# A change to a kernel

A Trainium2 kernel in raw Bass. Each change is traced through the code before it is run; then its result is given, and at the end why.

## The inputs

From the reference program:

~~~python
D_MODEL = 1024
BATCH = 1
SEQ = 256
DEPTH = 2
D_MIX = D_MODEL
HEAD_DIM = 64
A_HEADS = 4
A_WIDTH = A_HEADS * HEAD_DIM
A_CHUNK = 128
B_HEADS = 8
B_DK = 64
B_DV = 64
B_WIDTH = B_HEADS * B_DV
B_CONV = 4
B_CHUNK = 64
C_HEADS = 4
C_DK = 32
C_DV = 64
C_KEY = C_HEADS * C_DK
C_WIDTH = C_HEADS * C_DV
C_RANK = 16
C_TAU = 16.0
C_CHUNK = 64
D_FF = 2816
ALPHA = (2.0 * DEPTH) ** 0.25
BETA_INIT = (8.0 * DEPTH) ** -0.25
EPS = 1e-5
SPLITS = (A_WIDTH, A_WIDTH,
          3 * B_WIDTH, B_WIDTH, B_HEADS, B_HEADS,
          C_KEY, C_KEY, C_WIDTH, C_WIDTH, C_RANK)
D_IN = sum(SPLITS)
DEPTH_2 = 1
MIX_WIDTH = D_MODEL
A_WIDTH_2 = MIX_WIDTH // 2
B_WIDTH_2 = MIX_WIDTH - A_WIDTH_2
A_HEADS_2 = A_WIDTH_2 // HEAD_DIM
B_HEADS_2 = B_WIDTH_2 // (2 * HEAD_DIM)
DIL_PATTERNS = ((128, 1), (512, 4), (2048, 16))
BAND_BLOCK = 128
Q_BLOCK = 128
N_EXPERTS = 32
TOP_K = 4
D_FF_2 = D_MODEL
SWIGLU_LIMIT = 7.0
SWIGLU_ALPHA = 1.702
MOE_BLOCK = 128
RMS_EPS = 1e-6
def setup_inputs(seed=0):
    out = dict(first_inputs(seed))
    for name, value in second_inputs(seed + 1).items():
        if name != "x":
            out[name + "_2"] = value
    return out
def setup_inputs(seed=0):
    import zlib
    import numpy as np
    out = dict(_drawn_inputs(seed))
    spreads = {}
    factors = {'sgu_ln_g': 5.6,
     'sgu_ln_b': 8.0,
     'gla_gate_up': 2.705,
     'gla_gate_b': 5.015,
     'gla_norm_g': 2.787,
     'norm1_g_2': 3.433,
     'a_q_norm_g_2': 8.0,
     'a_k_norm_g_2': 8.0,
     'b_q_norm_g_2': 6.852,
     'b_k_norm_g_2': 6.672,
     'lambda_q1_2': 62.232,
     'lambda_k1_2': 200.0,
     'lambda_q2_2': 3.185,
     'diff_norm_g_2': 4.298,
     'b_router_2': 17.279,
     'b_gate_up_2': 38.856,
     'b_down_2': 48.944,
     'norm2_g_2': 2.814}
    for name, (base, spread) in spreads.items():
        noise = np.random.default_rng([zlib.crc32(name.encode()), seed]).standard_normal(out[name].shape)
        drawn = base * np.exp(spread * noise) if base else spread * noise
        out[name] = jnp.asarray(drawn.astype(out[name].dtype))
    for name, factor in factors.items():
        out[name] = (out[name] * factor).astype(out[name].dtype)
    return out
~~~

## The kernel

This version passes the check below. Parts that the changes do not touch are left out, as marked.

~~~python
import math
from contextlib import ExitStack
import concourse.bass as bass
from concourse import mybir
F32 = mybir.dt.float32
ALU = mybir.AluOpType
ACT = mybir.ActivationFunctionType
# ... lines 8 to 14 stand in the diff
PASSES = ((0, 0), (0, 1), (1, 0))
NEVER = -1e30
def ds1(i):
    return bass.ds(i, 1)
class Words:
    def __init__(self, memory, start, end):
        self.memory, self.at, self.end = memory, start, end
    def take(self, n):
        a = self.at
        self.at += n
        assert self.at <= self.end, (self.at, self.end)
        return self.memory[:, a:a + n]
    def rest(self):
        return Words(self.memory, self.at, self.end)
class Chain:
    def __init__(self, engine, sem):
        self.engine, self.sem, self.n = engine, sem, 0
# ... lines 32 to 49 left out
class Chip:
    def __init__(self, nc, D, T):
        self.nc, self.D, self.T = nc, D, T
        self.KD, self.NT = D // P, T // P
        self.words = 53120
        words = 1900 + (2 * self.NT + 2) * D + self.KD * T + RING * SLOT
        at = -(-nc.sbuf_base // 32) * 32
        self.memory = nc.alloc_sbuf_tensor("memory", [P, words], F32)
        self.rounded = nc.alloc_sbuf_tensor_at("memory_rounded", [P, words], F32R, offset=at)
        self.psum = nc.alloc_psum_tensor("banks", [P, 8, 512], F32)
# ... lines 60 to 64 left out
        self.later = w.take(P)
# ... lines 66 to 79 left out
        self.xT = w.take(self.KD * T).rearrange("p (k t) -> p k t", k=self.KD)
# ... lines 81 to 83 left out
        self.tmp = w.take(self.NT * D).rearrange("p (t d) -> p t d", t=self.NT)
# ... lines 85 to 90 left out
        self.once = semaphores(nc, "once", EXTRA)
    def slot(self, n):
        return n % RING
    def arrived(self, pe, n):
        pe.wait_ge(self.full[self.slot(n)], 16 * (n // RING + 1))
    def issue(self, sp, loads, lo, hi):
        for n in range(lo, min(hi, len(loads))):
            if n >= RING:
                sp.wait_ge(self.used, n - RING + 1)
            src = loads[n]
            dst = self.ring[:, self.slot(n), 0:src.shape[1] * src.shape[2]]
            sp.dma_start(dst.rearrange("p (a b) -> p a b", a=src.shape[1]), src)\
              .then_inc(self.full[self.slot(n)], 16)
def fill(chip, bank, n):
    for _ in range(n):
# ... lines 106 to 143 left out
    for tt in range(chip.NT):
# ... lines 145 to 149 left out
def post_norm(chip, s, gamma_beta, y_done, skip, eps, free_bank, between):
    nc, D = chip.nc, chip.D
    H = D // 2
    x, tmp, st, gbT = chip.x, chip.tmp, chip.stats, chip.gbT
# ... lines 154 to 176 left out
        def last_blocks(tt, lo=4, hi=8):
# ... lines 178 to 199 left out
        for tt in range(2):
# ... lines 201 to 238 left out
def ffn_phase(chip, s, spent, l, loads, base, F, FT, gamma_beta, skip, room, b_ada, rows_before, mod_before, on_gpsimd=None, columns=()):
    nc, D, KD, NT = chip.nc, chip.D, chip.KD, chip.NT
    STEPS, C = F // FT, FT // P
    gate, hidden = (chip.tmp[:, i, :].rearrange("p (t n) -> p t n", t=NT)[:, :, 0:FT] for i in range(2))
# ... lines 243 to 248 left out
    psum = chip.psum
# ... lines 250 to 262 left out
    first = range(2, 5)
# ... lines 264 to 276 left out
    with nc.Block() as block:
# ... lines 278 to 294 left out
        def _(pe):
            def gate_up_plain(tt):
                for q in range(2):
# ... lines 298 to 300 left out
                    rows = chip.ring[:, chip.slot(n), :].rearrange("p (k n) -> p k n", k=KD)
# ... lines 302 to 305 left out
            def gate_up(ft, tt):
# ... lines 307 to 310 left out
                for k in range(KD):
                    for xp, wp in PASSES:
                        rows = pairs[:, ft % 2, wp, :, :].rearrange("p q (k n) -> p q k n", k=KD)[:, :, k, :]
# ... lines 314 to 317 left out
            def turn(ft):
                pe.wait_ge(s["hidden"], NT * ft + NT)
                if ft >= 2:
                    pe.wait_ge(s["hidden_low"], ft - 1)
                for tt in range(NT):
                    for c in range(C):
                        j = tt * C + c
                        m = nc.tensor.transpose(psum[:, TURN + ft % 2, j * P:j * P + P],
                                                hidden[:, tt, c * P:c * P + P], chip.ident)
                m.then_inc(s["turned"], 1)
            def product(ft, tt, c, hp, wp, h):
                rows = down_rows[:, ft % 2, wp, :].rearrange("p (c n) -> p c n", c=C)
# ... lines 330 to 337 left out
            def down(ft):
                pe.wait_ge(s["hidden_low"], ft + 1)
                pe.wait_ge(chip.used, base + load_y(ft) + 1)
                last = ft == STEPS - 1
# ... lines 342 to 378 left out
        def _(act):
# ... lines 380 to 391 left out
            for ft in range(STEPS):
                silu(ft, 1)
                tiles = of_step(ft)
# ... lines 395 to 410 left out
        def _(dve):
# ... lines 412 to 425 left out
            def product(ft, tt):
# ... lines 427 to 438 left out
            for ft in range(STEPS):
                product(ft, 1)
                tiles = of_step(ft)
# ... lines 442 to 460 left out
def masks(chip, pool, chain):
    nc = chip.nc
    keep_where = nc.gpsimd.affine_select
    for m in (chip.chunk, chip.chunk_ones, chip.later):
        last = nc.gpsimd.memset(m, 1.0)
    chain(last)
    for m, cols in ((chip.chunk.rearrange("p (c n) -> p c n", c=2), 64), (chip.chunk_ones, P)):
        chain(keep_where(out=m, in_=m, compare_op=ALU.is_ge, fill=0.0, base=0,
                         pattern=[[-64, 2], [0, cols]], channel_multiplier=1))
        chain(keep_where(out=m, in_=m, compare_op=ALU.is_ge, fill=0.0, base=63,
                         pattern=[[64, 2], [0, cols]], channel_multiplier=-1))
    chain(nc.gpsimd.tensor_copy(chip.chunk_col, chip.chunk[:, 0:P:64]))
    chain(keep_where(out=chip.incl, in_=chip.chunk, compare_op=ALU.is_ge, fill=0.0, base=0,
                     pattern=[[1, P]], channel_multiplier=-1))
    chain(keep_where(out=chip.later, in_=chip.chunk, compare_op=ALU.is_gt, fill=0.0, base=0,
                     pattern=[[-1, P]], channel_multiplier=1))
# ... lines 477 to 491 left out
        chain(keep_where(out=m, in_=m, compare_op=ALU.is_ge, fill=0.0, base=0,
                         pattern=[[-2 * half, P // (2 * half)], [0, half]], channel_multiplier=1))
        chain(keep_where(out=m, in_=m, compare_op=ALU.is_ge, fill=0.0, base=half - 1,
                         pattern=[[2 * half, P // (2 * half)], [0, half]], channel_multiplier=-1))
# ... lines 496 to 498 left out
    chain(keep_where(out=m, in_=m, compare_op=ALU.is_ge, fill=0.0, base=0,
                     pattern=[[-32, 4], [0, 64]], channel_multiplier=1))
    chain(keep_where(out=m, in_=m, compare_op=ALU.is_ge, fill=0.0, base=31,
                     pattern=[[32, 4], [0, 64]], channel_multiplier=-1))
def constants(chip, s, x_in, c_in, loads):
    nc, NT = chip.nc, chip.NT
    c_rows = chip.norm_gb[0:8, 0, 0:P]
    with nc.Block() as block:
# ... lines 507 to 535 left out
        def block_of(tt, j):
            return (chip.xT[:, 4 * j:4 * j + 4, tt * P:tt * P + P],
                    chip.psum[:, 2 * tt + j, :].rearrange("p (k n) -> p k n", k=4))
# ... lines 539 to 554 left out
A_W, B_W, C_K, C_V = 256, 512, 128, 256
QKV0, Z0, M0, D_IN = 512, 2048, 2560, 3360
MT = (D_IN - M0) // 2
WIN_TILES = [("tokens", M0, MT), ("tokens", M0 + MT, MT),
# ... lines 559 to 562 left out
H_A, H_Z, H_M = 0, 512, 1024
H_COL = {M0: H_M, M0 + MT: H_M + MT, 0: H_A, Z0: H_Z}
BETA, DECAY, CQ, CK, CV, CR, CG = (H_M + v for v in (0, 8, 16, 144, 272, 528, 784))
# ... lines 566 to 576 left out
    for _, c0, n in WIN_TILES:
# ... lines 578 to 581 left out
def mix_phase(chip, s, spent, l, loads, base, par, gamma_beta, skip, room, rows_before, mod_before):
    nc, D, KD, NT = chip.nc, chip.D, chip.KD, chip.NT
    psum, ident = chip.psum, chip.ident
# ... lines 585 to 620 left out
    S = w.take(512).rearrange("p (b g v) -> p b g v", b=2, g=4)
# ... lines 622 to 627 left out
    rows, parT = w.take(P), w.take(52)
    bpar, gnorm = take3(2, 8), take3(2, 64)
    gate_up, gate_b, glowT = w.take(P), w.take(P), take3(NT, P)
    sp, spa, lg = take3(NT, 136), take3(NT, 136), take3(NT, 136)
# ... lines 632 to 646 left out
    with nc.Block() as block:
# ... lines 648 to 691 left out
        def _(pe):
# ... lines 693 to 746 left out
            def cumulate():
                pe.wait_ge(s["lg"], 1)
                for tt in range(NT):
                    bank = psum[:, 7 - tt, :]
# ... lines 751 to 985 left out
        def _(act):
            copy, func = nc.scalar.copy, nc.scalar.activation
            def evac(n):
                t, half = divmod(n, 2)
                kind, c0, cols = WIN_TILES[t]
# ... lines 991 to 1112 left out
        def _(dve):
# ... lines 1114 to 1173 left out
            def squares(tt):
# ... lines 1175 to 1177 left out
            def gated(tt):
# ... lines 1179 to 1182 left out
                gate = h[:, tt, H_Z:H_Z + 512].rearrange("p (g o v) -> p o g v", g=4, o=2)
                tt_op(gate, gate, split_heads(ob[:, tt, :, :]), ALU.mult).then_inc(s["b_out"], 1)
            def spatial_norm():
                dve.wait_ge(s["sgu_dev"], 1)
                for tt in range(NT):
                    v, st = h[:, tt, A_W:2 * A_W], sgst[:, tt, :]
# ... lines 1189 to 1273 left out
            for tt in range(NT):
# ... lines 1275 to 1277 left out
                gate = h[:, tt, CR:CR + 256].rearrange("p (h v) -> p h v", h=4)
# ... lines 1279 to 1350 left out
NE, TOP = 32, 4
# ... lines 1352 to 1368 left out
        self.acc = w.take(chip.NT * chip.D).rearrange("p (t d) -> p t d", t=chip.NT)
WIDE = 3 * P
N_OUT = 4
UNITS = 24
STEPS = 4
ALL = 2 * STEPS
def gate_up_pair(w_gate_up, e, j):
    return w_gate_up[0:1, ds1(e), 2 * j * P:2 * j * P + 2 * P, :].rearrange("a e (p c) n -> (a e p) (c n)", p=P)
def gate_up_rows(w_gate_up, e, k):
    j, c = divmod(k, 2)
    return gate_up_pair(w_gate_up, e, j)[:, c * SLOT:c * SLOT + SLOT]
def down_quad(w_down, e, j):
    return w_down[0:1, ds1(e), 4 * j * P:4 * j * P + 4 * P, :].rearrange("a e (p c) n -> (a e p) (c n)", p=P)
# ... lines 1382 to 1390 stand in the diff
def attend_loads(chip, w_in, w_out):
    project = [w_in[0:1, half * 4 * P:(half + 1) * 4 * P, t * 512:(t + 1) * 512]
               .rearrange("a (k p) n -> p (a k) n", p=P) for t in range(6) for half in range(2)]
    output = [w_out[0:1, 2 * P * i:2 * P * i + 2 * P, :].rearrange("a (k p) n -> p (a k) n", p=P)
              for i in range(N_OUT)]
    return project, output
SPLIT_WORDS = 4 * SLOT
PARTS_WORDS = SPLIT_WORDS + 2 * SLOT
class AttendRoom:
    def __init__(self, chip, parts, later, words, routed):
# ... lines 1401 to 1403 left out
        self.gate1 = self.b_down = chip.norm_gb[:, 0, :]
        w = Words(words, 0, words.shape[1])
        take3 = lambda a, b: w.take(a * b).rearrange("p (a b) -> p a b", a=a)
        self.proj = take3(chip.NT, 3072)
        self.gatesT = w.take(chip.T)
        at = w.at
# ... lines 1410 to 1415 left out
        last = words[:, at + 2 * SLOT:at + 3 * SLOT]
# ... lines 1417 to 1422 left out
        self.st, self.hst = w.take(32), w.take(192)
        self.wr = take3(8, NE)
        self.br, self.cst = w.take(NE), w.take(NE)
        self.ones, self.before = w.take(P), w.take(P)
        self.gains = w.take(4)
# ... lines 1428 to 1435 stand in the diff
PIECES = ((0, P), (P, WIDE))
def attend_phase(chip, s, spent, routed, room, par, loads, base, n_project, b_down, mod_row, w_gate_up, b_gate_up, w_down, rows_before):
    nc, D, KD, NT = chip.nc, chip.D, chip.KD, chip.NT
    psum, ident = chip.psum, chip.ident
    (norm1, a_q, a_k, b_q, b_k, lq1, lk1, lq2, lk2, diff_g, norm2, w_router, b_router) = par
    proj, st, hst, lam4 = room.proj, room.st, room.hst, room.lam4
# ... lines 1442 to 1447 left out
    squares = chip.tmp.rearrange("p t (k n) -> p (t k) n", k=4)
    halves = [slice(64 * c, 64 * c + 64) for c in range(2)]
# ... lines 1450 to 1455 left out
    o_ss = lambda i: hst[:, 168 + 2 * i:170 + 2 * i]
# ... lines 1457 to 1460 left out
    o_rows = lambda n: proj[:, :, 1536 * (n // STEPS) + P * (n % STEPS):][:, :, 0:P]
    with nc.Block() as block:
        @block.sync
        def _(sp):
# ... lines 1465 to 1480 left out
            for dst, src in small:
                sp.dma_start(dst, src).then_inc(s["small"], 16)
            for dst, src in thin:
                sp.dma_start(dst, src, allow_slow_non_contiguous=True).then_inc(s["small"], 16)
            chip.issue(sp, loads, base + RING, base + RING + 4)
            sp.wait_ge(s["x_final"], NT)
            sp.dma_start(room.gate1, mod_row[0:1, 2 * D:3 * D].to_broadcast([P, D])).then_inc(s["gate1"], 16)
            for r in range(0, P, NE):
                sp.dma_start(bias_raw[r:r + NE, :].rearrange("e (g n) -> e g n", g=2),
                             b_gate_up[0:1, :, :].rearrange("a e (g h n) -> (a e) h g n", g=2, h=2)[:, (r // NE) % 2, :, :])\
# ... lines 1491 to 1515 stand in the diff
            sel = nc.gpsimd.affine_select
            pool.sem_clear(spent)
            nc.gpsimd.iota(room.distance[:, 0:P], pattern=[[-1, P]], base=0, channel_multiplier=1)
# ... lines 1519 to 1547 left out
        def _(pe):
# ... lines 1549 to 1559 left out
            def unit(u):
# ... lines 1561 to 1564 left out
                first = True
                for j in range(2):
# ... lines 1567 to 1569 left out
                    for tt in range(NT):
                        for xp, wp in PASSES:
                            rows = split[:, u % 4, wp, :].rearrange("p (k n) -> p k n", k=2)
# ... lines 1573 to 1576 left out
                            first = False
                m.then_inc(s["split_used"], 1)
            def turn_heads(n):
# ... lines 1580 to 1582 left out
                bank = (4, 6, 0, 2)[n]
# ... lines 1584 to 1587 left out
            def score(n):
# ... lines 1589 to 1594 left out
                if n == 5:
                    pe.wait_ge(s["mixT"], 1)
# ... lines 1597 to 1602 left out
            def turn_w(n):
                if n < STEPS:
                    pe.wait_ge(s["exp"], n + 1)
                else:
                    pe.wait_ge(s["w"], n - STEPS + 1)
# ... lines 1608 to 1611 left out
            def pv(n):
# ... lines 1613 to 1622 left out
                m.then_inc(s["pv"], 1)
            def turn_a():
                pe.wait_ge(s["o"], STEPS)
# ... lines 1626 to 1628 left out
                m.then_inc(s["mix_turned"], 1)
            def turn_b(i):
                pe.wait_ge(s["d_out"], i + 1)
                pe.wait_ge(s["scored"], STEPS + 3 + i % 2)
                if i >= 2:
                    pe.wait_ge(s["mixT"], i)
                for tt in range(NT):
                    m = nc.tensor.transpose(psum[:, pair(STEPS + i) + 1, tt * P:tt * P + P], o_rows(STEPS + i)[:, tt, :], ident)
                m.then_inc(s["mix_turned"], 1)
            def output(k, tts=(0, 1), parts=(0, 1)):
                n = OUT + k // 2
                if tts[0] == 0 or parts == (0,):
                    chip.arrived(pe, n)
                    pe.wait_ge(s["mixT"], 1 if k < STEPS else k - STEPS + 2)
# ... lines 1643 to 1716 left out
            def turn_x(tt, h):
                pe.wait_ge(s["x_new"], 1 if tt == 0 else 2 + h)
# ... lines 1719 to 1737 left out
            logits(1, 1).then_inc(s["r_mm"], 1)
# ... lines 1739 to 1751 left out
        def _(act):
# ... lines 1753 to 1760 left out
            def x_lead(k):
                act.wait_ge(s["ht"], k + 1)
                func(x_parts[:, 0, k, :], chip.xT[:, k, :], ACT.Identity, bias=shift1T[:, k:k + 1]).then_inc(s["x_lead"], 1)
            def evac(t):
                act.wait_ge(s["split_used"], 4 * t + 4)
                bank = 2 * (t % 2)
                copy(proj[:, :, 512 * t:512 * t + 512], psum[:, bank:bank + 2, :]).then_inc(s["evac"], 1)
            def square_heads(n):
                act.wait_ge(s["evac"], (1, 2, 4, 5)[n])
                if n >= 2:
                    act.wait_ge(s["h_ss"], n - 1)
                func(head_squares(n), heads(n), ACT.Square).then_inc(s["sq_heads"], 1)
            def rms_heads(n):
                act.wait_ge(s["h_ss"], n + 1)
                func(head_rms(n), head_ss(n), ACT.Sqrt, bias=chip.eps[:, 2:3], scale=1 / HD).then_inc(s["h_rms"], 1)
            def take_keys(kind):
                act.wait_ge(s["heads_turned"], 2 * kind + 2)
                bank = (6, 2)[kind]
                copy(kT[kind].rearrange("p g (t n) -> p t g n", t=NT),
                     psum[:, bank:bank + 2, :].rearrange("p t (g n) -> p t g n", g=4)).then_inc(s["k_T"], 1)
            def exps(n):
                act.wait_ge(s["t_max"], n + 1)
                for c in range(2):
                    for tt, (a, b) in enumerate(PIECES):
                        i = 2 * c + tt
                        part = t_buf[:, n % 2, c, a:b]
                        m = func(part, part, ACT.Exp, scale=ATT_SCALE, bias=peak(n)[:, i:i + 1],
                                 accum_out=sums(n)[:, i:i + 1])
                m.then_inc(s["exp"], 1)
            def take_w(n):
                act.wait_ge(s["w_turned"], n + 1)
                if n >= 2:
                    act.wait_ge(s["pv"], n - 1)
                src = psum[:, pair(n):pair(n) + (2 if n < STEPS else 1), 0:WIDE]
                copy(wT[:, n % 2, 0:src.shape[1], :], src).then_inc(s["wT"], 1)
            def take_a():
                act.wait_ge(s["mix_turned"], 1)
                copy(chip.xT[:, 0:4, :].rearrange("p k (t n) -> p t k n", t=NT),
                     psum[:, 4:6, :].rearrange("p t (k n) -> p t k n", k=4)).then_inc(s["mixT"], 1)
            def take_b(i):
                act.wait_ge(s["mix_turned"], i + 2)
                copy(chip.xT[:, STEPS + i, :], psum[:, pair(STEPS + i) + 1, 0:chip.T]).then_inc(s["mixT"], 1)
# ... lines 1803 to 1809 stand in the diff
                func(o_rms(i), o_ss(i), ACT.Sqrt, bias=chip.eps[:, 2:3], scale=1 / P).then_inc(s["d_rms"], 1)
            func(squares[:, 0:4, :], chip.xT[:, 0:4, :], ACT.Square).then_inc(s["sq_act"], 1)
            lead(0)
            lead(1)
# ... lines 1814 to 1836 left out
            func(st[:, 20:22], st[:, 22:24], ACT.Exp).then_inc(s["lam_e"], 1)
# ... lines 1838 to 1865 left out
            copy(chip.bias_table[halves[0], :], bias_raw[halves[0], :]).then_inc(s["bias_lead"], 1)
            act.wait_ge(s["bias_lead"], 1)
            copy(chip.bias_low[halves[1], :], bias_raw[halves[1], :]).then_inc(s["bias_lead"], 1)
# ... lines 1869 to 1891 left out
            def first_blocks(tt):
                act.wait_ge(s["x_turned"], 2 * tt + 1)
                for k in range(4):
                    m = func(chip.xT[:, k, tt * P:tt * P + P], psum[:, 4 + 2 * tt, k * P:k * P + P], ACT.Identity,
                             scale=gain2T[:, k:k + 1])
# ... lines 1897 to 1903 stand in the diff
            square(1)
            act.wait_ge(s["n_ss"], 2)
            func(st[:, 2:4], st[:, 0:2], ACT.Sqrt, bias=chip.eps[:, 2:3], scale=1 / D).then_inc(s["n_rms"], 1)
            act.wait_ge(s["rank"], 1)
            for tt in range(NT):
                m = func(routed.gates[:, tt, :], room.logit[:, tt, 0:NE], ACT.Exp, bias=st[:, 10 + tt:11 + tt])
# ... lines 1910 to 1913 left out
        def _(dve):
# ... lines 1915 to 1940 left out
            def small_ones():
                dve.wait_ge(s["small"], 16 * SMALL)
                chain(tt_op(lam4[:, 0:4:2, :], lam4[:, 0:4:2, :], lam4[:, 1:4:2, :], ALU.mult))
                red(st[:, 22:24], lam4[:, 0:4:2, :], AX, ALU.add).then_inc(s["lam"], 1)
# ... lines 1945 to 1962 left out
            def sum_heads(n):
                dve.wait_ge(s["sq_heads"], n + 1)
                red(head_ss(n).rearrange("p (t h) -> p t h", t=NT),
                    head_squares(n).rearrange("p t (h d) -> p t h d", d=HD), AX, ALU.add).then_inc(s["h_ss"], 1)
# ... lines 1967 to 1974 left out
            def take_queries(kind):
                dve.wait_ge(s["heads_turned"], 2 * kind + 1)
                bank = (4, 0)[kind]
# ... lines 1978 to 2009 left out
            def take_o(n):
                dve.wait_ge(s["pv"], n + 1)
                if n < STEPS:
                    chain(recip(sums(n), sums(n)))
                    for tt in range(NT):
                        src = psum[:, pair(n), 0:2 * P].rearrange("p (c t d) -> p c t d", c=2, t=NT)[:, :, tt, :]
# ... lines 2016 to 2028 left out
            tt_op(squares[:, 4:8, :], chip.xT[:, 4:8, :], chip.xT[:, 4:8, :], ALU.mult).then_inc(s["sq_dve"], 1)
# ... lines 2030 to 2117 left out
            norm_o(3)
            dve.wait_ge(s["bias_lead"], 2)
            tt_op(chip.bias_table[halves[1], :], bias_raw[halves[1], :], chip.bias_low[halves[1], :].bitcast(F32), ALU.subtract)
            dve.wait_ge(s["gate1"], 16)
# ... lines 2122 to 2129 stand in the diff
            def last_blocks(tt):
                dve.wait_ge(s["x_turned"], 2 * tt + 2)
                for k in range(4, 8):
                    m = ts(chip.xT[:, k, tt * P:tt * P + P], psum[:, 5 + 2 * tt, (k - 4) * P:(k - 3) * P],
# ... lines 2134 to 2141 left out
            dve.wait_ge(s["r_mm"], 1)
# ... lines 2143 to 2164 left out
CAP = 64
ACC, GATE_BANK, UP_BANK, Y_BANK, SHARED_BANK = 0, 4, 5, 6, 7
EXPERTS = ("gates tables_turned gatesT down_rows xe_low chain picked gu_read g_ready sig gated hidden sel back back_turned back_out gathered rows_out rows_turned xe "
           "turned act ye scat last_half down_bias tables scat_first first_rows last_rows")
def reach(eng, sem, value):
    if not isinstance(value, int) or value > 0:
        eng.wait_ge(sem, value)
def first_experts_loads(w_gate_up):
    return [gate_up_rows(w_gate_up, 0, k).unsqueeze(1) for k in range(RING)]
D_EXPERT = 1024
HALF = D_EXPERT // 2
EXPERT_WORDS = 2 * CAP + 256 + 256 + 3 * HALF + 2 * 8 * CAP + HALF + 3
LATE_WORDS = 2048 + 256 + 256 + 1 + 4 * 1024 + 256 + NE + 1 + 6 * SLOT + 2 * P
# ... lines 2178 to 2193 stand in the diff
        self.bias_row, self.bias = w.take(2048), chip.norm_gb.rearrange("p s d -> p (s d)")
        self.sel = w.take(256).rearrange("p (t n) -> p t n", t=2)
        self.idle = w.take(1)
        self.sig = w.take(1024)
        self.gate, self.up, self.ye = (w.take(1024) for _ in range(3))
        self.selT = w.take(256).rearrange("p (t n) -> p t n", t=2)
        self.rows_of_e = w.take(256).rearrange("p (t n) -> p t n", t=2)
        self.places = w.take(2 * P).rearrange("p (a n) -> p a n", a=2)
        self.xeT, self.actT = chip.xT[:, :, 0:P], chip.xT[:, :, P:2 * P]
        rest = w.take(6 * SLOT).rearrange("p (s n) -> p s n", s=6)
        self.rows = [chip.ring[:, i, :] for i in range(6)] + [rest[:, i, :] for i in range(6)]
# ... lines 2205 to 2211 stand in the diff
def experts_phase(chip, s, spent, base, routed, room, gatesT, b_down_rows, b_down, w_gate_up, b_gate_up, w_down, out):
    nc, D, KD, NT = chip.nc, chip.D, chip.KD, chip.NT
    psum, ident = chip.psum, chip.ident
    G8, D4 = KD, KD // 2
    LAST = NE - 1
    first_turn = lambda e: isinstance(e, int) and e == 0
    outside = lambda e: isinstance(e, int) and e == -1
    CYCLE = 2 * RING
    assert LOADS == CYCLE and CYCLE - G8 == D4
    def number(e, j):
# ... lines 2222 to 2235 stand in the diff
    def slot(e, j):
        i = once(e, j)
        if i is not None:
            return room.once[i]
        p = in_cycle(e, j)[0]
        return chip.ring[:, chip.slot(base + p), :] if p < RING else room.more[p - RING]
    def full(e, j):
        i = once(e, j)
        if i is not None:
            return chip.once[i]
        p = in_cycle(e, j)[0]
        return chip.full[chip.slot(base + p)] if p < RING else chip.more[p - RING]
    def filled(e, j):
        if once(e, j) is not None:
            return 16
        p, turn, beyond = in_cycle(e, j)
# ... lines 2252 to 2258 stand in the diff
        p = in_cycle(e, j)[0]
        if p >= RING:
            return room.double[(p - RING) // 2]
        i = chip.slot(base + p)
        return chip.ring[:, i:i + 2, :].rearrange("p s n -> p (s n)")
# ... lines 2264 to 2270 stand in the diff
        return full(e, j - j % 2), filled(e, j - j % 2)
# ... lines 2272 to 2281 stand in the diff
        return room.xeT if isinstance(e, int) and e == LAST else room.actT
    halves = [slice(CAP * h, CAP * h + CAP) for h in range(2)]
    with nc.Block() as block:
        @block.sync
        def _(sp):
            down_rows = lambda e, k: down_pair(w_down, e, k)
            def load(e, j, src):
                if not isinstance(e, int) or number(e, j) >= CYCLE:
                    sp.wait_ge(chip.used, emptied(e, j))
                sp.dma_start(slot(e, j), src).then_inc(full(e, j), 16)
            def load_both(e, j, src):
                sp.wait_ge(chip.used, emptied(e, j + 1))
                sp.dma_start(both(e, j), src).then_inc(full(e, j), 16)
            def turn(e):
                if isinstance(e, int) and e == LAST:
                    for k in range(G8):
                        load(LAST, k, gate_up_rows(w_gate_up, LAST, k))
                    for k in range(D4):
                        load(LAST, G8 + k, down_rows(LAST - 1, k))
                    return
# ... lines 2302 to 2325 stand in the diff
                load(NE, k, down_rows(LAST, k))
            sp.wait_ge(chip.used, emptied(NE, D4 - 1))
            for c, sem in enumerate((full(NE, D4 - 1), s["last_half"])):
                part = slice(c * D_EXPERT, c * D_EXPERT + D_EXPERT)
                sp.dma_start(slot(NE, D4 - 1)[:, part], down_rows(LAST, D4 - 1)[:, part]).then_inc(sem, 16)
# ... lines 2331 to 2338 left out
        def _(pe):
            mm = nc.tensor.matmul
            def gate_up(e, tiles, between=None, later=None):
                pe.wait_ge(s["xe"], e + 1)
# ... lines 2343 to 2350 left out
                for k in tiles:
                    pe.wait_ge(*landed(e, k))
                    rows = slot(e, k)
# ... lines 2354 to 2361 left out
                    if k == 5 and later:
                        later()
            def down(e, j0, tiles=range(D4), bank=Y_BANK):
                if tiles[0] == 0:
                    pe.wait_ge(s["act"], e)
# ... lines 2367 to 2380 stand in the diff
                return isinstance(e, int) and e == NE and i == D4 - 1
            def turn_back(e):
                pe.wait_ge(s["back"], e)
                pe.wait_ge(s["act"], e)
# ... lines 2385 to 2394 left out
            def turn_rows(e):
# ... lines 2396 to 2399 left out
                for c in range(4):
                    bank = Y_BANK if outside(e) and c >= 2 else SHARED_BANK
# ... lines 2402 to 2414 left out
            def turn_hidden(e):
                pe.wait_ge(s["hidden"], e + 1)
                if isinstance(e, int) and e == LAST:
                    pe.wait_ge(s["back_out"], LAST)
                else:
                    pe.wait_ge(s["xe"], e + 2)
# ... lines 2421 to 2424 left out
            def scatter(e):
                pe.wait_ge(s["ye"], e)
# ... lines 2427 to 2441 left out
            def turn(e):
                gate_up(e, range(AHEAD if isinstance(e, int) and e == 1 else 0, G8), lambda: middle(e))
                turn_rows(e)
                down(e, G8)
                turn_hidden(e)
                scatter(e)
# ... lines 2448 to 2451 left out
            gate_up(0, range(G8), lambda: middle(0), lambda: turn_rows(0))
            add_x(chip, 1, 1)
            fill(chip, Y_BANK, 1)
# ... lines 2455 to 2470 stand in the diff
            turn_hidden(LAST)
            down(LAST, G8, (2, 3))
            down(NE, 0, (0,), GATE_BANK)
            scatter(LAST)
# ... lines 2475 to 2478 left out
        def _(act):
# ... lines 2480 to 2491 left out
            def take_gathered(e):
# ... lines 2493 to 2498 left out
                m.then_inc(s["xe"], 1)
            def sigmoid(e):
                act.wait_ge(s["g_ready"], e + 1)
                nc.scalar.activation(room.sig, room.gate, ACT.Sigmoid, scale=1.702).then_inc(s["sig"], 1)
# ... lines 2503 to 2523 left out
            copy(routed.acc[:, 0, 0:512], psum[:, 0, :]).then_inc(s["first_rows"], 1)
            act.wait_ge(s["scat"], NE)
            copy(routed.acc[:, 1, 0:512], psum[:, 2, :]).then_inc(s["last_rows"], 1)
        @block.vector
        def _(dve):
# ... lines 2529 to 2543 left out
            def weights_of_tokens():
                chain = Chain(dve, s["chain"])
                st = chip.stats
# ... lines 2547 to 2549 left out
                tt_op(routed.gates, routed.gates, each_col(st[:, 40:42], NE), ALU.mult).then_inc(s["gates"], 1)
# ... lines 2551 to 2560 left out
            def pick(e):
                ts(room.pick, room.halves, room.rows[:, ds1(e)], None, ALU.mult).then_inc(s["picked"], 1)
            def activate(e):
                dve.wait_ge(chip.used, taken(e, G8))
                reach(dve, s["turned"], e)
                ts(room.gate, psum[:, GATE_BANK, :], 7.0, None, ALU.min).then_inc(s["g_ready"], 1)
                ts(room.up, psum[:, UP_BANK, :], 7.0, -7.0, ALU.min, ALU.max).then_inc(s["gu_read"], 1)
# ... lines 2568 to 2570 left out
                dve.wait_ge(s["sig"], e + 1)
                tt_op(room.gate, room.gate, room.sig, ALU.mult).then_inc(s["gated"], 1)
# ... lines 2573 to 2576 left out
            def take_down(e, done, bank=Y_BANK):
                dve.wait_ge(chip.used, done)
                reach(dve, s["scat"], e - 1)
                tt_op(room.ye, psum[:, bank, :], gate2, ALU.mult).then_inc(s["ye"], 1)
# ... lines 2581 to 2611 left out
def late_round(chip, s, routed, room, w_gate_up, b_gate_up, w_down, e, half, gate2_row, out):
    nc, D, KD, NT = chip.nc, chip.D, chip.KD, chip.NT
    psum, ident, rows = chip.psum, chip.ident, room.rows
    flat = lambda b, n: psum[:, b:b + n, :].rearrange("p b n -> p (b n)")
    columns = lambda x, k: x.rearrange("p (j n c) -> p j c n", j=KD // 2, c=2)[:, k // 2, k % 2, :]
    with nc.Block() as block:
# ... lines 2618 to 2695 left out
        def _(dve):
# ... lines 2697 to 2719 left out
            for tt in range(NT):
                acc = routed.acc[:, tt, :]
# ... lines 2722 to 2738 left out
def second_half(chip, s_attend, s_first, s_late, routed, par, loads, base, n_project, mod_row, w_gate_up, b_gate_up, w_down, b_down, out, rows_before):
    nc = chip.nc
    with nc.sbuf_tensor("attend_words", [P, ATTEND_WORDS], F32) as words:
        with nc.sbuf_tensor("attend_parts", [P, PARTS_WORDS], F32R) as parts:
            pass
        with nc.sbuf_tensor("attend_later", [P, PARTS_WORDS], F32) as later:
# ... lines 2745 to 2748 left out
    with nc.sbuf_tensor("late_room", [P, LATE_WORDS], F32) as words:
        late_experts(chip, s_late, routed, LateRoom(chip, words), w_gate_up, b_gate_up, w_down, mod_row[0:1, 5 * chip.D:6 * chip.D], out)
FFN_STEP = 256
WIDE_SET, SLIM_SET = 100, 30
# ... lines 2753 to 2757 left out
def build(nc, a, out):
    DEPTH, D, F = a["ffn1_w1"].shape
    T = a["x"].shape[1]
    alpha = (2.0 * DEPTH) ** 0.25
    chip = Chip(nc, D, T)
    wide, slim = semaphores(nc, "wide", WIDE_SET), semaphores(nc, "slim", SLIM_SET)
# ... lines 2764 to 2768 left out
    loads, base = [], []
# ... lines 2770 to 2779 left out
    for l in range(DEPTH):
        def ffn(i, on_gpsimd=None, columns=()):
# ... lines 2782 to 2786 left out
            with nc.sbuf_tensor(f"ffn_room_{l}_{i}", [P, chip.words - chip.fixed], F32R) as room:
# ... lines 2788 to 2792 left out
        with nc.sbuf_tensor(f"mix_room_{l}", [P, chip.words - chip.fixed], F32) as room:
# ... lines 2794 to 2820 left out
~~~

## The check

Each version is built for the chip and then run in the instruction-level simulator with its race detector on. The run must end, and the outputs must be finite and agree with the reference within bounds. A version can fail by a data race, a semaphore race, a deadlock, NaN or inf, wrong values, a read of memory that it has not written, or a refusal by the build. The simulator fills memory that was never written with NaN and refuses most reads of bytes that still belong to an earlier tile.

## Change 1, to the kernel above

~~~diff
--- before.py
+++ after.py
@@ -8,7 +8,8 @@
 AX = mybir.AxisListType.X
 P = 128
 RING = 6
-EXTRA, APART = 8, 18
+GROUPS = ((8, 4), (18, 4))
+EXTRA = sum(n for _, n in GROUPS)
 SLOT = 2048
 F32R = mybir.dt.float32r
 MOD_BANK = 7
@@ -1382,9 +1383,12 @@
 def down_pair(w_down, e, k):
     j, c = divmod(k, 2)
     return down_quad(w_down, e, j)[:, c * SLOT:c * SLOT + SLOT]
-FREE_EARLY = 7
-def once_rows(w_gate_up, w_down, i):
-    return down_pair(w_down, APART - 1, i) if i < 4 else gate_up_rows(w_gate_up, APART + 1, i - 4)
+def load_once(chip, sp, room, w_down, i):
+    e, k = [(e, k) for e, n in GROUPS for k in range(n)][i]
+    dst, src = room.once[i], down_pair(w_down, e - 1, k).rearrange("p (c n) -> p c n", c=2)
+    if len(dst.shape) == 4:
+        src = src.rearrange("p c (h n) -> p c h n", h=2)
+    sp.dma_start(dst, src).then_inc(chip.once[i], 16)
 def add_x(chip, tt, h):
     chip.nc.tensor.matmul(chip.psum[:, ACC + 2 * tt + h, :], chip.ident, chip.x[:, tt, h * 512:h * 512 + 512], start=True, stop=True,
                           skip_group_check=True)
@@ -1428,8 +1432,13 @@
         self.mod2T = take3(3, chip.KD)
         self.logit, self.marked = take3(chip.NT, NE + TOP), take3(chip.NT, NE + TOP)
         acc = routed.acc.rearrange("p t d -> p (t d)")
-        self.once = [later[:, 0:SLOT], later[:, SLOT:2 * SLOT], last, acc, words[:, 2 * SLOT:3 * SLOT],
-                     *(v.rearrange("p a b -> p (a b)") for v in (chip.tmp, chip.xT)), words[:, at + 3 * SLOT:at + 4 * SLOT]]
+        in_two = lambda v: v.rearrange("p (c n) -> p c n", c=2)
+        self.product = self.proj[:, :, 2048:3072]
+        first_kind = self.proj[:, :, 512:1536]
+        o_columns = self.proj.rearrange("p t (k n) -> p t k n", k=2)[:, :, :, 0:512]
+        self.once = [in_two(later[:, 0:SLOT]), in_two(later[:, SLOT:2 * SLOT]), first_kind, chip.tmp, in_two(last), in_two(acc),
+                     o_columns, self.product]
+        self.spare = words[:, at + 3 * SLOT:]
         self.t_buf = acc[:, 0:4 * WIDE].rearrange("p (b c n) -> p b c n", b=2, c=2)
         self.rows_rms = acc[:, 4 * WIDE:4 * WIDE + chip.T]
 ATTEND_WORDS = 6144 + 256 + SLOT + 3 * WIDE + 4 * WIDE + 2048 + 4 * HD + P + 32 + 192 + 8 * NE + 2 * NE + 2 * P + 4 + 24 + 10 * NE - 2 * NE + 4 * TOP
@@ -1491,25 +1500,27 @@
                     .then_inc(s["bias"], 16)
             chip.issue(sp, loads, base + RING + 4, OUT + RING)
             sp.wait_ge(s["split_used"], UNITS)
-            once = lambda i: sp.dma_start(room.once[i], once_rows(w_gate_up, w_down, i)).then_inc(chip.once[i], 16)
+            once = lambda i: load_once(chip, sp, room, w_down, i)
             for m in range(RING, 2 * RING - 1):
                 dst = room.more[m - RING]
                 sp.dma_start(dst, gate_up_rows(w_gate_up, *divmod(m, KD))).then_inc(chip.more[m - RING], 16)
             once(0)
             once(1)
+            sp.wait_ge(s["pv"], STEPS)
+            once(2)
+            sp.wait_ge(s["h_ss"], 4)
+            once(3)
             chip.issue(sp, loads, OUT + RING, OUT + RING + 2)
             sp.wait_ge(s["pv"], ALL)
             sp.dma_start(room.more[RING - 1], gate_up_rows(w_gate_up, *divmod(2 * RING - 1, KD))).then_inc(chip.more[RING - 1], 16)
-            once(2)
-            once(3)
+            once(4)
+            once(5)
             chip.issue(sp, loads, OUT + RING + 2, OUT + RING + 3)
-            sp.wait_ge(s["mixT"], 1 + STEPS)
-            once(4)
+            sp.wait_ge(s["mix_turned"], 1 + STEPS)
+            once(6)
             chip.issue(sp, loads, OUT + RING + 3, OUT + RING + N_OUT)
             sp.wait_ge(s["n_ss"], NT)
-            once(5)
-            sp.wait_ge(s["r_mm"], 1)
-            once(6)
+            once(7)
         @block.gpsimd
         def _(pool):
             chain = Chain(pool, s["pchain"])
@@ -1803,7 +1814,7 @@
             def o_squares(i):
                 act.wait_ge(s["o"], STEPS + i + 1)
                 for tt in range(NT):
-                    m = func(squares[:, tt, 0:P], o_rows(STEPS + i)[:, tt, :], ACT.Square, accum_out=o_ss(i)[:, tt:tt + 1])
+                    m = func(room.product[:, tt, 0:P], o_rows(STEPS + i)[:, tt, :], ACT.Square, accum_out=o_ss(i)[:, tt:tt + 1])
                 m.then_inc(s["d_ss"], 1)
             def o_deviation(i):
                 act.wait_ge(s["d_ss"], i + 1)
@@ -1897,7 +1908,7 @@
                 m.then_inc(s["hT_first"], 1)
             def square(tt):
                 act.wait_ge(s["x_new"], 1 + 2 * tt)
-                func(chip.tmp[:, tt, :], chip.x[:, tt, :], ACT.Square, accum_out=st[:, tt:tt + 1]).then_inc(s["n_ss"], 1)
+                func(room.product[:, tt, :], chip.x[:, tt, :], ACT.Square, accum_out=st[:, tt:tt + 1]).then_inc(s["n_ss"], 1)
             square(0)
             first_blocks(0)
             first_blocks(1)
@@ -2122,8 +2133,8 @@
             def new_x(tt, cols, *mixed):
                 dve.wait_ge(*mixed)
                 both = psum[:, 2 * tt:2 * tt + 2, :].rearrange("p b n -> p (b n)")
-                chain(tt_op(chip.tmp[:, tt, cols], room.gate1[:, cols], both[:, cols], ALU.mult))
-                tt_op(chip.x[:, tt, cols], chip.x[:, tt, cols], chip.tmp[:, tt, cols], ALU.add).then_inc(s["x_new"], 1)
+                chain(tt_op(room.product[:, tt, cols], room.gate1[:, cols], both[:, cols], ALU.mult))
+                tt_op(chip.x[:, tt, cols], chip.x[:, tt, cols], room.product[:, tt, cols], ALU.add).then_inc(s["x_new"], 1)
             new_x(0, slice(0, D), s["mixed"], 1)
             new_x(1, slice(0, D // 2), s["mixed"], 2)
             new_x(1, slice(D // 2, D), chip.used, OUT + N_OUT)
@@ -2178,16 +2189,16 @@
 class ExpertRoom:
     def __init__(self, chip, words, attend):
         self.double, self.more, self.once = attend.double, attend.more, attend.once
-        w = Words(words, 0, EXPERT_WORDS)
+        wide, w = Words(attend.spare, 0, 4 * HALF), Words(chip.xT.rearrange("p k t -> p (k t)"), 0, EXPERT_WORDS - 4 * HALF)
         take3 = lambda a, b: w.take(a * b).rearrange("p (a b) -> p a b", a=a)
         self.bias = chip.bias_table.rearrange("p (g n) -> p g n", g=2)
         self.pick, self.halves, self.rows = chip.bias_pick, chip.bias_halves, chip.bias_rows
         self.sel = take3(chip.NT, CAP)
         self.back = take3(chip.NT, P)
         self.scatterT = take3(chip.NT, P)
-        self.gate, self.up, self.sig = (w.take(HALF) for _ in range(3))
+        self.gate, self.up, self.sig = (wide.take(HALF) for _ in range(3))
         self.xeT, self.actT = take3(8, CAP), take3(8, CAP)
-        self.ye = self.xe = w.take(HALF)
+        self.ye = self.xe = wide.take(HALF)
 class LateRoom:
     def __init__(self, chip, words):
         w = Words(words, 0, words.shape[1])
@@ -2205,7 +2216,7 @@
 def store(chip, sp, routed, out, tt, done):
     sp.dma_start(out[0:1, tt * P:tt * P + P, :].rearrange("b p d -> (b p) d"), routed.acc[:, tt, :]).then_inc(done, 16)
 AHEAD = 2
-QUIET = 12
+QUIET = 24
 class Passed:
     def __init__(self):
         self.tiles = 0
@@ -2222,14 +2233,19 @@
         return j if first_turn(e) else G8 + LOADS * (e - 1) + j
     def taken(e, j):
         return base + j if first_turn(e) else e * LOADS + (base + j - D4)
-    apart = number(APART, G8)
+    groups = [(number(e, G8), tiles) for e, tiles in GROUPS]
     passed = Passed()
+    def passed_at(n):
+        return sum(tiles for start, tiles in groups if n >= start + tiles)
     def once(e, j):
-        return number(e, j) - apart if isinstance(e, int) and apart <= number(e, j) < apart + EXTRA else None
+        for start, tiles in groups:
+            if isinstance(e, int) and start <= number(e, j) < start + tiles:
+                return passed_at(start) + number(e, j) - start
+        return None
     def in_cycle(e, j):
         if isinstance(e, int):
             n = number(e, j)
-            turn, p = divmod(n if n < apart else n - EXTRA, CYCLE)
+            turn, p = divmod(n - passed_at(n), CYCLE)
             return p, 0, turn
         beyond, p = divmod(G8 + j - passed.tiles, CYCLE)
         return p, e, beyond - 1
@@ -2252,7 +2268,7 @@
         first = 16 * ((base + p) // RING + 1) if p < RING else 16
         return first + 16 * beyond if isinstance(e, int) else turn * 16 + (first + 16 * beyond)
     def alone(e, j):
-        return once(e, j) is not None or isinstance(e, int) and (number(e, j) < CYCLE or last_tiles(e, j))
+        return once(e, j) is not None or isinstance(e, int) and (number(e, j) < CYCLE + D4 or last_tiles(e, j))
     def last_tiles(e, j):
         return isinstance(e, int) and number(e, j) >= number(LAST, 0)
     def both(e, j):
@@ -2264,7 +2280,7 @@
     def landed(e, j):
         if last_tiles(e, j) and j % 2:
             p = in_cycle(e, j)[0]
-            alone_so_far = 3 if e == NE else 2
+            alone_so_far = (3 if e == NE else 2) + (p < D4)
             return full(e, j), 16 * ((base + p) // RING + alone_so_far) if p < RING else 16 * alone_so_far
         if alone(e, j):
             return full(e, j), filled(e, j)
@@ -2272,10 +2288,18 @@
     def emptied(e, j):
         if not isinstance(e, int):
             return taken(e, j - CYCLE + 1)
-        n = number(e, j) - CYCLE
-        if n + CYCLE >= apart:
-            n -= EXTRA
-        return base + (n if n < apart else n + EXTRA) + 1
+        n = number(e, j)
+        n -= passed_at(n) + CYCLE
+        for start, tiles in groups:
+            if n >= start:
+                n += tiles
+        return base + n + 1
+    def block_of(tile, c, h):
+        if len(tile.shape) == 4:
+            return tile[:, c, h, :]
+        if len(tile.shape) == 3:
+            return tile[:, c, h * HALF:h * HALF + HALF]
+        return tile[:, c * D_EXPERT + h * HALF:c * D_EXPERT + h * HALF + HALF]
     def rows_in(e):
         return room.actT if first_turn(e) else room.xeT
     def act_rows(e):
@@ -2302,24 +2326,27 @@
                 if not isinstance(e, int):
                     j0 = 0
                 else:
-                    j0 = D4 // 2 if e == 1 else (EXTRA - D4) // 2 if e == APART + 1 else 0
+                    j0 = D4 // 2 if e == 1 else 0
                 for j in range(j0, G8 // 2):
-                    load_both(e, 2 * j, gate_up_pair(w_gate_up, e, j))
-                if isinstance(e, int) and e == APART:
-                    return
-                load_both(e, G8, down_quad(w_down, e - 1, 0))
-                load_both(e, G8 + 2, down_quad(w_down, e - 1, 1))
+                    if isinstance(e, int) and e == 1:
+                        load(e, 2 * j, gate_up_rows(w_gate_up, e, 2 * j))
+                        load(e, 2 * j + 1, gate_up_rows(w_gate_up, e, 2 * j + 1))
+                    else:
+                        load_both(e, 2 * j, gate_up_pair(w_gate_up, e, j))
+                for j in range(2):
+                    if once(e, G8 + 2 * j) is None:
+                        load_both(e, G8 + 2 * j, down_quad(w_down, e - 1, j))
             sp.dma_start(b_down_rows[0:NE, :], b_down[0:1, :, :].rearrange("a e n -> (a e) n")).then_inc(s["down_rows"], 16)
-            for i in range(FREE_EARLY, EXTRA):
-                sp.dma_start(room.once[i], once_rows(w_gate_up, w_down, i)).then_inc(chip.once[i], 16)
             turn(1)
-            passed.tiles = 0
-            with sp.Fori(2, APART) as e:
-                turn(e)
-            for e in range(APART, APART + 3):
-                turn(e)
-            passed.tiles = EXTRA
-            with sp.Fori(APART + 3, LAST) as e:
+            passed.tiles, first = 0, 2
+            for group, tiles in GROUPS:
+                with sp.Fori(first, group) as e:
+                    turn(e)
+                turn(group)
+                turn(group + 1)
+                passed.tiles += tiles
+                first = group + 2
+            with sp.Fori(first, LAST) as e:
                 turn(e)
             turn(LAST)
             for k in range(D4 - 1):
@@ -2367,14 +2394,13 @@
                     reach(pe, s["ye"], e - 1 if bank == Y_BANK else 0)
                 for i in tiles:
                     pe.wait_ge(*landed(e, j0 + i))
-                    rows = slot(e, j0 + i)
+                    tile = slot(e, j0 + i)
                     for c in range(2):
                         k = 2 * i + c
                         if in_halves(e, i) and c == 1:
                             pe.wait_ge(s["last_half"], 16)
                         for h in range(2):
-                            m = mm(psum[halves[h], bank, :], act_rows(e - 1)[:, k, :],
-                                   rows[:, c * D_EXPERT + h * HALF:c * D_EXPERT + h * HALF + HALF],
+                            m = mm(psum[halves[h], bank, :], act_rows(e - 1)[:, k, :], block_of(tile, c, h),
                                    start=(k == 0), stop=(k == KD - 1))
                     m.then_inc(chip.used, 1)
             def in_halves(e, i):
@@ -2455,16 +2481,17 @@
             gate_up(1, range(AHEAD))
             turn_hidden(0)
             turn(1)
-            passed.tiles = 0
-            with pe.Fori(2, QUIET) as e:
+            passed.tiles, first = 0, 2
+            for group, tiles in GROUPS:
+                with pe.Fori(first, group) as e:
+                    turn(e)
+                turn(group)
+                passed.tiles += tiles
+                first = group + 1
+            with pe.Fori(first, QUIET) as e:
                 turn(e)
             add_bias()
-            with pe.Fori(QUIET, APART) as e:
-                turn(e)
-            for e in range(APART, APART + 2):
-                turn(e)
-            passed.tiles = EXTRA
-            with pe.Fori(APART + 2, LAST) as e:
+            with pe.Fori(QUIET, LAST) as e:
                 turn(e)
             gate_up(LAST, range(G8), lambda: turn_back(LAST))
             down(LAST, G8, (0, 1))
~~~

### Trace

1. The diff, hunk by hunk.
 - Constants: EXTRA stays 8 (4+4); APART becomes GROUPS ((8,4),(18,4)).
 - `load_once` replaces `once_rows`: only down tiles of experts 7 and 17, with 3-D or 4-D destinations.
 - AttendRoom: `once` = later[0], later[1], proj 512:1536, chip.tmp, last, acc, o_columns, product (proj 2048:3072); new `spare`.
 - attend sync queue: loads 2 to 7 move, with waits pv 4, h_ss 4, pv ALL, mix_turned 5, n_ss 2.
 - attend act/vector: squares and new_x scratch move from chip.tmp to room.product.
 - ExpertRoom: gate, up, sig, ye move to `spare`; the rest to chip.xT.
 - QUIET 24; numbering functions; `alone`, `landed`, `emptied`; `block_of`; the sync and PE loops.

2. Numbering. `number(e,j)` = 8+LOADS(e-1)+j with LOADS=12. Group 8: number(8,8)=8+84+8=100, tiles 100..103. Group 18: 8+204+8=220, tiles 220..223. `passed_at(n)` counts a group when n ≥ start+tiles, so at 100 it is 0, at 104 it is 4, at 220 it is 4, at 224 it is 8. `once` gives 0..3 and 4..7. `load_once` lists (8,0..3),(18,0..3) and loads from w_down[e-1], that is 7 and 17. `down(e, G8)` in turn(8) uses `act_rows(7)`, so the source matches.

3. Shape of the cycle. Before group 8, expert e≥1 starts at 8+12(e-1), whose p is 8 (mod 12). After four extras the start is shifted by -4: turn(9) has number 104, less 4 = 100, p=4. After eight: turn(19) number 224-8=216, p=0. Pairs stay even-aligned. A pair of p 4,5 or 0,1 in the ring needs `chip.slot(base+p)` even so that `i:i+2` does not wrap; the old code used all even p's too, so base evenness is the same requirement.

4. In a loop, `in_cycle` for symbolic e: `divmod(G8+j-passed.tiles, CYCLE)`, returning (p, e, beyond-1). For e=2 concrete: n=20, turn 1, p=8. Symbolic with passed 0: j=0 gives beyond 0, p 8, count e-1=1. Agreed. Passed 4: n=8+12(e-1)+j-4, turn = e-1+(4+j)//12; symbolic the same. Passed 8: 0+j, same. Python floor division never sees a negative.

5. `emptied` for integers. It is called for e=8, 9, 18, 19, LAST, NE and 1. Take number(9,0)=104: n=104-4-12=88, no group reached, result base+89. The physical tile at cycle index 100 previously held cycle index 88, whose number is 88. Good. number(9,8)=112: 96, group not reached, base+97. Tile at index 108, before it index 96 = number 96. Good. For e=10, j=0, symbolic: `taken(e, j-CYCLE+1)` = 12e+base+j-11-4 = 120+base-15 = base+105. number(10,0)=116, index 112, predecessor index 100 = number 104, so base+105. Correct. For e=9 a symbolic formula would give base+93, more than 89, harmless but unused.
 number(18,0)=212: 212-4-12=196≥100, so +4=200, base+201: index 208, predecessor 196 → number 200. Good. number(19,0)=224: 224-8-12=204; +4=208; 208≥220 no; base+209. Index 216, predecessor 204 → number 208. Good. number(19,8)=232: 212+4=216, base+217; index 224, predecessor 212 → number 216. Good. LAST=31: number 368; 348+4=352, +4=356; base+357. Index 360, predecessor 348 → 356. Good.
 For symbolic e=20: 240+base-15=base+225; index 228, predecessor 216→number 224. Right.

6. PE loops. `Fori(2,8)`, turn(8), passed=4, `Fori(9,18)`, turn(18), passed=8, `Fori(19,24)`, add_bias, `Fori(24,31)`. Does PE's turn(e) reach tiles of e+1? `turn` reads gate_up(e), down(e,G8); nothing of e+1 except AHEAD for 1. In symbolic e=9, passed=4: number(9,0) in cycle 100 → count e+beyond-1 = 9+0-1=8, p 4; 100=8·12+4. Agreed. The sync queue's turn(8) loads gate/up tiles only, once(8,8) being non-None; turn(9) concrete.

7. `filled`, now with changed loading granularity. `alone` now covers number < CYCLE+D4 = 16, that is turn 1, p 0..3 (number 12..15, turn(1)'s j=4..7). In old code these were load_both. Each now increments its own semaphore. So odd slots p=1 and p=3 get one extra increment. Pair semaphores are on even tiles. `landed` for last tiles with odd j: `alone_so_far` = 2 or 3, plus (p<4). LAST: number 368+k less 8 = 360+k, p=k for k 0..7; odd p=1,3: increments to date: first (turn 0, initial via attend loads), number 13/15, then this: third. Value 16·((base+p)//RING+3). Here (base+p)//RING counts prior fills, so the first experts fill is +1, second +2, third +3. Right: 2+1. p=5: fills 1 and 2. p=7: more, 16·2. Good. Then G8+k, p=8..11: 2. NE: number 380 → 372, p=0..3: alone_so_far 3+1=4 for p=1,3. Good. (In the old code NE's p were the same after 8 extras, with 3.) Turn 1's even tiles: `filled` first+16·turn; number 12, turn 1, p 0, first+16. Good. Turn(1)'s down tiles, number 16..19, p 4..7, still load_both with `landed` pair value on the even tile. `load(e,...)` waits `emptied(1,4)`: n=12, 0 → base+1. number ≥ CYCLE true. For tile 13: base+2. Good.

8. `load_once` shapes. src: `down_pair(...)` is [128, 2048] viewed (c n)=[P,2,1024]. in_two: [P,2,1024]. first_kind proj[:, :, 512:1536]: [P,2,1024]. chip.tmp [P,NT=2,D=1024]. o_columns: proj viewed (k n), k=2, n=1536, sliced 0:512: [P,2,2,512]; src split h=2 of n=512. `block_of` 4-D tile[:, c, h, :]; matches. product 3-D. All matmul movings are step-1 rows of 512. Is the dtype of proj F32 while `later` F32: the old set mixed words, tmp, acc and xT too; all F32.

9. Which once tile is where: index 2 = first_kind (proj 512:1536), who reads it? heads(n): proj columns of t 0..5; evac (1,2,4,5)[n] implies queries/keys of kind a at t=0,1 and v at t=2, kind b at t=3,4, v at 5. So proj 0:512 = q_a, 512:1024 = k_a, 1024:1536 = v_a, 1536:2048 q_b, 2048:2560 k_b, 2560:3072 v_b. o_rows(n) = proj from 1536·(n//4)+128·(n%4): o_a in 0:512, o_b in 1536:2048. first_kind covers k_a and v_a. The wait pv≥4 means PE finished its last read of v_a (n=0..3). k_a is read by turn_heads, which precedes score and pv on PE; also by rms/normalisation, which precede turning. Closed: pv n≥ requires wT, exp, scored.

10. Once 3 = chip.tmp after h_ss≥4. Who uses tmp? `squares = chip.tmp...`; head_squares is in a hidden line. h_ss 4 means VectorE finished summing all four head_squares, if these live in tmp. Later users printed: o_squares, square, new_x, all moved to product. first `squares[:,0:4]` users precede the norm. Other uses may lie in left-out lines, for instance norm_o or the rest of take_o (2016–2028); those are not printed. Since the wait `h_ss` is chosen as the last of the squares' readers, the printed lines agree.

11. Product = proj 2048:3072 = k_b and v_b. o_squares(i) on ScalarE writes product[:, tt, 0:128], that is 2048:2176, k_b columns, after `s["o"] ≥ STEPS+i+1`. o(4+i) follows pv(4+i), which follows scores; k_b was read by turn_heads long before. 0:128 is k_b, not v_b, so pv(5) reading v_b 2560:3072 is untouched. Good. new_x writes all of product, v_b included, on VectorE after s["mixed"]≥1, output matmuls after all pv on PE's queue: mixT up to 5 needed. Closed. WAW between o_squares (ScalarE) and new_x (VectorE): d_ss is waited by o_deviation on ScalarE, d_rms by norm_o on VectorE before new_x: `norm_o(3)` precedes. Closed.
 square(tt) on ScalarE writes product[:, tt, :] after x_new ≥ 1+2tt: x_new 1 is new_x(0) done; 3 is both halves for tt=1. The second read of product in new_x is done by then. Its writes do not overlap other tt. Same relation as before with tmp.

12. Once 6 = o_columns: proj columns 0:512 and 1536:2048. Readers: turn_a reads o_a, and turn_b reads o_b; mix_turned ≥5 after turn_a and four turn_b. PE reads are complete. Are there other readers? o_squares read o_rows, ordered by d_ss before norm_o, d_out, turn_b. q_a, q_b earlier. Closed. The sync race: DMA writes follow the semaphore.

13. Once 7 = product after n_ss≥2: square(1) completed, and x_new 3. mod. Any later use of product in attend? None printed. Once 4 = last and 5 = acc after pv ALL: old once(2), once(3) were exactly last and acc at that point; t_buf and rows_rms sit in acc. rows_rms at acc 1536:1792; a later reader is unprinted, yet acc was loaded at this same place before. Unchanged.

14. ExpertRoom. attend.spare = words[:, at+3*SLOT:]; the old once[7] was words[at+3·SLOT: at+4·SLOT]. wide takes 2048 words. Old index 7 was loaded in the experts phase (`FREE_EARLY`), so this region is dead by then. But ExpertRoom formerly lay in words from 0: that overlaps proj, now holding once 2, 6, 7; hence the move. New narrow part: EXPERT_WORDS-4·HALF = 128+256+256+1024+3=1667 in chip.xT (2048 words). take: sel 128, back 256, scatterT 256, xeT 512, actT 512 = 1664. Fits.

15. Does the experts phase still read chip.xT or write it early? Old once(6) was xT, loaded after `r_mm`, so xT is dead after attention's router product. The old room's sel etc. lay at words 0. `gatesT` = room.gatesT at words 6144, not moved. Is the old `words[2·SLOT:3·SLOT]` (proj) still otherwise used? No. Dtype: xT reads by matmul as F32, unchanged. The late round uses chip.xT after; a Block boundary separates.

16. The spare's last 2048: does `at+4·SLOT` hold st, wr, br, and logit/marked? Take order after at is left out, but st comes later via w.take; old once[7] bounds at+3S:at+4S were full in the experts phase, and `Words(attend.spare,0,4*HALF)` covers the same range. Memory previously written in attention is not read before being rewritten: sig, gate, up, ye each are written first.

17. Are room.more and room.double (parts/last?) in conflict with `last`? Old list held `last` too. acc as once 5: the final `copy(routed.acc...)` happens after scat; but acc is used at group 18 whereas formerly acc was used at expert 18 too (i=3, down 17). Now same time. Does anything write acc earlier? first_rows copies at the end. Fine. chip.tmp during experts: old once[5] read it in expert 19; now turn 8; free.

18. add_bias moves from expert 12 to 24. It reads down_rows/gatesT; `b_down_rows` DMA at the start of sync. Its destination and gatesT must survive to 24. b_down = chip.norm_gb; gatesT in words 6144:6400, which nothing overwrites. Accumulation into ACC banks: order of adding does not matter. add_bias as concrete code may wait for s["down_rows"] 16 and so on: monotone. If a left-out vector line (down_bias) ties a loop position to QUIET, it uses the same name.

19. QUIET used with Fori(first=19, 24): non-empty. Block count grows, code only. SyncE's unit: `first`, group loops 2..8, 10..18, 20..31. turn(9), turn(19) concrete; `passed.tiles` for them is not consulted since integers use passed_at. Passed is shared among engines: after sync passed=8; act, vector blocks use `taken` at most; PE resets to 0. `slot(NE,...)` are integers. Good.

20. `chip.used` increments per tile: down increments once per tile, including once tiles; `taken` counts all. Unchanged.

21. The issue order on the sync queue in attend: waits pv 4 and h_ss 4 now precede `chip.issue(OUT+RING..+2)`, the output loads needing `used`. Does pv 4 or h_ss 4 depend on those loads? Loads up to OUT+RING are issued before; output matmuls use n=OUT.. OUT+3. base+... OUT+RING onwards are the first experts' ring tiles, not needed by attention. No cycle. later[0], later[1] are loaded as before after split_used.

22. Weighed. All numbering, semaphore values and buffer lifetimes examined agree. Riskiest new access is the early DMA into chip.tmp, closed by `sp.wait_ge(s["h_ss"], 4)` with every printed later scratch use moved to `room.product`; the left-out normalisation lines cannot be checked. The forecast is that the version passes.

Verdict before the run: it passes the check (chance of passing: 77 in 100).

### Result

The version passed the check. It also gave the right result on a Trainium2 chip.

## Why change 1 passed

A near version failed with a data race:

~~~text
RaceCondition: Single-core race (core 0)
WRITE(attend_words) without proper synchronization with prior op WRITE(attend_words) that updates once6 to 16, but this WRITE only waited on once6 >= 0. The prior op is SDMA packets on HWDGE queue of SP (qSPDynamicHW) engines 0,1,2,3,4,5,6,7,8,9,10,11,12,13,14,15 (#319 on engine 0).
Prior Instruction I-9857 :  SP DMACopy wait:S[wide45]>=5 out=[dt.float32@attend_words_set:[[14668, 128], [1536, 4], [1, 512]]] in=[dt.float32@in_w_down_2_set+17825792:[[4096, 128], [512, 4], [1, 512]]] queue=qSPDynamicHW mode=Copy oob_is_err=True cce_op=AluOpType.bypass single_packet=False ant_dge_precooked=True  update:S[once6]+=16
[cut]
~~~

From that version to this one (the hunks that bear on the fault; 4 others are left out):

~~~diff
--- before.py
+++ after.py
@@ -9,5 +9,5 @@
 P = 128
 RING = 6
-GROUPS = ((8, 4), (13, 2), (18, 4))
+GROUPS = ((8, 4), (18, 4))
 EXTRA = sum(n for _, n in GROUPS)
 SLOT = 2048
@@ -1439,6 +1438,6 @@
         o_columns = self.proj.rearrange("p t (k n) -> p t k n", k=2)[:, :, :, 0:512]
         self.once = [in_two(later[:, 0:SLOT]), in_two(later[:, SLOT:2 * SLOT]), first_kind, chip.tmp, in_two(last), in_two(acc),
-                     o_columns, self.product, in_two(chip.xT.rearrange("p k t -> p (k t)")),
-                     in_two(words[:, at + 3 * SLOT:at + 4 * SLOT])]
+                     o_columns, self.product]
+        self.spare = words[:, at + 3 * SLOT:]
         self.t_buf = acc[:, 0:4 * WIDE].rearrange("p (b c n) -> p b c n", b=2, c=2)
         self.rows_rms = acc[:, 4 * WIDE:4 * WIDE + chip.T]
@@ -2193,5 +2190,5 @@
     def __init__(self, chip, words, attend):
         self.double, self.more, self.once = attend.double, attend.more, attend.once
-        w = Words(words, 0, EXPERT_WORDS)
+        wide, w = Words(attend.spare, 0, 4 * HALF), Words(chip.xT.rearrange("p k t -> p (k t)"), 0, EXPERT_WORDS - 4 * HALF)
         take3 = lambda a, b: w.take(a * b).rearrange("p (a b) -> p a b", a=a)
         self.bias = chip.bias_table.rearrange("p (g n) -> p g n", g=2)
@@ -2200,7 +2197,7 @@
         self.back = take3(chip.NT, P)
         self.scatterT = take3(chip.NT, P)
-        self.gate, self.up, self.sig = (w.take(HALF) for _ in range(3))
+        self.gate, self.up, self.sig = (wide.take(HALF) for _ in range(3))
         self.xeT, self.actT = take3(8, CAP), take3(8, CAP)
-        self.ye = self.xe = w.take(HALF)
+        self.ye = self.xe = wide.take(HALF)
 class LateRoom:
     def __init__(self, chip, words):
~~~

The easiest place to break was `ExpertRoom`. The new `once` list puts expert weights into `proj`, which is taken first from `words`: `first_kind`, `o_columns` and `product`. They must stay there until turns 8 and 18 multiply by them. The passing version builds the room from `Words(attend.spare, 0, 4 * HALF)` and `Words(chip.xT.rearrange("p k t -> p (k t)"), 0, EXPERT_WORDS - 4 * HALF)`, so none of its scratch lies in `proj`.

The near version kept `w = Words(words, 0, EXPERT_WORDS)`, that is words 0:3715. `o_columns` covers words 0:512, 1536:2048, 3072:3584 and 4608:5120. `sel`, `back` and parts of `scatterT`, `up`, `sig`, `actT` and `ye` fall on it. The message names the earlier op: the SP DMACopy `I-9857` into `attend_words`, pattern `[1536, 4], [1, 512]`, updating `once6`. The later writer waited only on `once6 >= 0`. It is not named; likely it is the first scratch write there.

A wait alone would have left the weights overwritten (not run). The near version could not use the passing version's home, because the last two entries of its `once` list held `chip.xT` and `words[:, at + 3 * SLOT:at + 4 * SLOT]`; dropping group `(13, 2)` frees both. The rule is from the message and the code: a write over a DMA's destination must be ordered after that DMA, as by a wait on its semaphore.

The trace in hindsight. The forecast was right. Step 14 decided it: the old room "overlaps proj, now holding once 2, 6, 7; hence the move", with 1667 words allowed and 1664 taken of the 2048 in `chip.xT`.

Step 16 is false in "The spare's last 2048": `Words(attend.spare, 0, 4 * HALF)` takes the first 2048 words. Step 21 is false in "the output loads needing `used`": output loads are `OUT` to `OUT+3`, while `OUT + RING` is `OUT+6`; its later words give the expert tiles.

Steps 9, 10, 12 and 19 rest partly on left-out lines. The pass settles for the simulator step 10's doubt about `chip.tmp`. Step 22 named that DMA as riskiest; the near run points to the scratch room instead.

To carry over. When a change prefetches weights into a region that looks dead, list in words every later scratch layout cut from the same tensor, and check that none covers the weights between their load and their last read.
